# A change to a kernel

A Trainium2 kernel in raw Bass. Each change is traced through the code before it is run; then its result is given, and at the end why.

## The inputs

From the reference program:

~~~python
D_MODEL = 1024
BATCH = 1
SEQ = 1024
DEPTH = 1
DEC_BATCH = 1
DEC_SEQ = 512
PAST_LEN = 128
GRID_W = 64
N_BRANCH = 3
BRANCH_W = D_MODEL // 2
NA_HEAD_DIM = 64
NA_HEADS = BRANCH_W // NA_HEAD_DIM
NA_KH = 8
NA_KW = 16
NA_QC = 16
NA_KB = NA_QC + NA_KW
NA_NCB = GRID_W // NA_QC
DN_HEAD_DIM = 128
DN_HEADS = BRANCH_W // DN_HEAD_DIM
DN_CHUNK = 64
CONV_W = 4
LRU_WIDTH = BRANCH_W
LRU_BLOCKS = 8
LRU_BLOCK_W = LRU_WIDTH // LRU_BLOCKS
LRU_C = 8.0
D_FF = 4 * D_MODEL
SPLIT_SIZES = (3 * BRANCH_W, 3 * BRANCH_W, BRANCH_W, 2 * DN_HEADS, 2 * DN_HEADS, LRU_WIDTH, LRU_WIDTH, N_BRANCH * D_MODEL)
D_IN_PROJ = sum(SPLIT_SIZES)
NORM_EPS = 1e-6
kernel_name = "hybrid_na_gdn_rglru_encoder"
~~~

The reference program's inputs, by name, type and shape:

~~~text
x_prompt: float32 [1, 1024, 1024]
x_sample: float32 [1, 512, 1024]
norm1: float32 [1, 1024]
w_in: float32 [1, 1024, 7696]
na_rpb: float32 [1, 8, 15, 31]
dn_conv_w: float32 [1, 4, 1536]
dn_a_log: float32 [1, 2, 4]
dn_dt_bias: float32 [1, 2, 4]
dn_norm: float32 [1, 128]
lru_conv_w: float32 [1, 4, 512]
lru_conv_b: float32 [1, 512]
lru_w_r: float32 [1, 2, 8, 64, 64]
lru_b_r: float32 [1, 2, 512]
lru_w_i: float32 [1, 2, 8, 64, 64]
lru_b_i: float32 [1, 2, 512]
lru_lam: float32 [1, 2, 512]
w_br: float32 [1, 3, 512, 1024]
w_out: float32 [1, 1024, 1024]
norm2: float32 [1, 1024]
w_mlp1: float32 [1, 1024, 4096]
w_mlp2: float32 [1, 4096, 1024]
norm_f: float32 [1024]
~~~

## The kernel

This version passes the check below. Parts that the changes do not touch are left out, as marked.

~~~python
from contextlib import ExitStack
import concourse.bass as bass
import numpy as np
from concourse import mybir
F32 = mybir.dt.float32
F32R = mybir.dt.float32r
U8 = mybir.dt.uint8
ACT = mybir.ActivationFunctionType
ALU = mybir.AluOpType
AX = mybir.AxisListType
P = 128
D = 1024
KD = D // P
SEG = [(0, 1024), (1024, 512)]
T = 1536
NT = T // P
TB = 512
NTB = T // TB
EPS = 1e-6
BW = 512
# ... lines 21 to 25 left out
NDR = 2 * NA_KH - 1
NDC = 2 * NA_KW - 1
NEG = -1e30
HEADS = 4
# ... lines 30 to 38 left out
N_MIX = 37
N_GATE = 24
def dsl(i, n=1):
    return bass.ds(i * n, n)
class Space:
# ... lines 44 to 52 left out
    def sb(self, name, shape, dt=F32):
        return self.ctx.enter_context(self.nc.sbuf_tensor(f"{self.name}_{name}", [P] + list(shape), dt))
# ... lines 55 to 58 left out
    def ps(self, name, shape):
        return self.ctx.enter_context(self.nc.psum_tensor(f"{self.name}_{name}", [P] + list(shape), F32))
# ... lines 61 to 81 left out
class Chain:
    def __init__(self, eng, sem, i, per):
        self.eng, self.sem, self.i, self.per, self.n = eng, sem, i, per, 0
    def add(self, ins):
        ins.then_inc(self.sem, 1)
        self.n += 1
        return ins
    def link(self, ins):
        self.add(ins)
        self.wait()
    def wait(self):
        self.eng.wait_ge(self.sem, self.i * self.per + self.n)
    def end(self):
        assert self.n == self.per, self.n
# ... lines 96 to 106 left out
NA_COLS = 2 * NA_KW
# ... lines 108 to 111 left out
NA_TYPES = 3
NA_GROUP = 8
NH_PAIR = BW // P
NR = T // GRID
# ... lines 116 to 138 left out
PADW = T + 6
# ... lines 140 to 146 left out
def conv_steps(dve, c, out, xpad, cw, bias=None):
    for j in range(CW):
        for o, (b, n) in zip((0, 1024 + 3), SEG):
            dst, src = out[:, b:b + n], xpad[:, o + j:o + j + n]
# ... lines 151 to 157 left out
def front(nc, sources, gain, w, proj, o_t, conv_w, conv_b, w_r, b_r, w_i, b_i, lam, u_hi, u_lo, ident, ones, rpb, v_mid, near,
          bias_t, g_rows, cols, a_log, dt_bias, dn_w, dn_y):
    CT = BW // P
# ... lines 161 to 179 left out
    NYB = 5
# ... lines 181 to 193 left out
    with Space(nc, "pj") as s:
# ... lines 195 to 199 left out
        bias = s.sb("bias", [2, 2, CT])
# ... lines 201 to 206 left out
        ss, ms, rr, rstd = (s.sb(v, [NT]) for v in ("ss", "ms", "rr", "rstd"))
        dcw, eps = s.sb("dcw", [NDU, CW]), s.sb("eps", [1])
        def placed(shapes):
            with ExitStack() as region:
                return [region.enter_context(nc.sbuf_tensor(f"pj_{name}", [P] + shape, F32)) for name, shape in shapes]
        x, xn, uf, junk = placed([("x", [XR, D]), ("xn", [2, D]), ("uf", [2, KD, P]), ("junk", [D])])
        xpad, xc, gt, ti, a, rt, m, tg, sg, h = placed([("xpad", [PADW])] + [(v, [T]) for v in (
            "xc", "gt", "ti", "a", "rt", "m", "tg", "sg")] + [("h", [2, T])])
        xq, yd, th, sq = (s.sb(v, shape) for v, shape in (("xq", [2, PADW]), ("yd", [NYB, T]), ("th", [T]), ("sq", [2, NTB, TB])))
# ... lines 216 to 235 left out
        chain, conv_chain, conv_done, gates_mm, params_done, exp_ready, exp_done = (s.sem(v) for v in (
# ... lines 237 to 258 left out
        def _(sp):
# ... lines 260 to 296 left out
            def near_run(ty, c, n, at, frm):
                row = NDR * NA_COLS
# ... lines 299 to 310 left out
            def bias_tables(p):
                if p == 2:
                    sp.wait_ge(shut_made, 1)
                    flat = near.rearrange("n c k -> (n c) k")
# ... lines 315 to 441 left out
        def _(act):
# ... lines 443 to 482 left out
            for p in range(1, NSL + 1):
                if is_gate[p - 1]:
# ... lines 485 to 488 left out
                    act.activation(stage[:, b].rearrange("p (a n) -> p a n", a=NTB), acc[:, b * NTB:(b + 1) * NTB], ACT.Tanh,
                                   scale=0.5).then_inc(ev_tanh, 1)
# ... lines 491 to 633 left out
        def _(dve):
# ... lines 635 to 697 left out
            def decays():
                c = Chain(dve, dchain, 0, 7 + LOG1P_STEPS)
                dve.wait_ge(dprm_in, 32)
                dve.wait_ge(a_in, 16)
                c.link(dve.tensor_scalar(ar[r96, :], ar[r96, :], dt[r96, :], None, ALU.add))
                c.link(dve.scalar_tensor_tensor(t1[r96, :], ar[r96, :], -1.0, ar[r96, :], ALU.mult, ALU.max))
                dve.sem_inc(abs_in, 1)
                dve.wait_ge(dexp_done, 1)
                log1p_steps(dve, c, e[r96, :], z[r96, :], z2[r96, :], t1[r96, :])
                c.link(dve.scalar_tensor_tensor(t1[r96, :], ar[r96, :], 0.0, t1[r96, :], ALU.max, ALU.add))
                dve.wait_ge(decay_exp, 1)
                c.link(dve.tensor_scalar(t1[r96, :], t1[r96, :], ea[r96, :], -1.0, ALU.mult, ALU.mult))
                c.add(dve.tensor_tensor_scan(gf[r96, :], ones[r96, :], t1[r96, :], 0.0, ALU.mult, ALU.add))
                c.add(dve.tensor_tensor_scan(gb[r96, ::-1], ones[r96, :], t1[r96, ::-1], 0.0, ALU.mult, ALU.add))
                dve.wait_ge(beta_in, 1)
                c.link(dve.tensor_scalar(br[r96, :], br[r96, :], 1.0, 0.5, ALU.add, ALU.mult))
                dve.sem_inc(sums, 2)
                c.end()
            dve.wait_ge(zeroed, 4)
            for p in range(1, NSL + 1):
# ... lines 718 to 765 left out
                if p == DN0 - 1:
                    dve.wait_ge(dcw_in, 16 * NDU)
                    flat = dcw[:].rearrange("p u j -> p (u j)")
# ... lines 769 to 804 left out
def attention(nc, proj, v_mid, bias_t, o_t, ident, masks):
    U = NH_PAIR * NA_UNITS
    NBB = 4
    NVG = 8
    KMAX = max(na_keys(g)[1] for g in range(NR // NA_GROUP)) * NA_COLS
# ... lines 810 to 823 left out
    with Space(nc, "na") as s:
# ... lines 825 to 827 left out
        scored, biased, exped, recip, normed, turned, copied, mixed, out_done, v_turned, v_copied, seen = (s.sem(x) for x in (
# ... lines 829 to 832 left out
        bias = s.sb("bias", [NBB, 2, KMAX])
# ... lines 834 to 951 left out
        def _(dve):
            for u in range(U + 2):
                if u < U:
# ... lines 955 to 958 left out
                    for h in range(2):
                        if u >= 2:
                            dve.wait_ge(exped, 2 * (u - 2) + h + 1)
                        dve.sem_inc(seen, 1)
# ... lines 963 to 994 left out
        def _(act):
            for u in range(U + 1):
                if u < U:
                    width = unit(u)[-1]
                    for h in range(2):
# ... lines 1000 to 1002 left out
                        act.activation(pr[:, u % 2 * 2 + h, 0:width], sc[:, u % 2 * 2 + h, 0:width], ACT.Exp,
                                       bias=nmax[:, 2 * u + h:2 * u + h + 1], scale=-1.0,
                                       accum_out=rsum[:, 2 * u + h:2 * u + h + 1]).then_inc(exped, 1)
                m = u - 1
                if m >= 0:
                    width = unit(m)[-1]
                    for h in range(2):
                        act.wait_ge(turned, 2 * m + h + 1)
# ... lines 1011 to 1026 stand in the diff
        for d in range(2):
            blocks = work[:].rearrange("p (c two m) -> p c two m", two=2, m=m)[:, :, 1 - d]
            pool.wait_ge(chain, n)
            pool.memset(work[:], 0.0).then_inc(chain, 1)
            pool.wait_ge(chain, n + 1)
            pool.memset(blocks, 1.0).then_inc(chain, 1)
            keep(n + 2, blocks, [[-2 * m, P // (2 * m)], [0, m]], -d * m, 1)
            keep(n + 3, blocks, [[2 * m, P // (2 * m)], [0, m]], m - 1 + d * m, -1)
            pool.wait_ge(chain, n + 4)
            pool.tensor_copy(join[:, v, d], work[:]).then_inc(chain, 1)
# ... lines 1037 to 1078 stand in the diff
        four = lambda a: a.rearrange("p (a n) -> p a n", n=P)
# ... lines 1080 to 1097 stand in the diff
            sp.dma_start(nw[:], norm_w.rearrange("(p a) -> p a", a=1)).then_inc(S["prm_in"], 16)
            def load_y(h):
                if h >= 2:
                    sp.wait_ge(S["new_mm"], (h - 1) * 24)
                    sp.wait_ge(S["qd"], (h - 1) * 2)
# ... lines 1103 to 1111 stand in the diff
                sp.wait_ge(S["out_done"], i + 1)
                sp.dma_start(flat(o_t[dsl(i + HEADS)].rearrange("a p n -> p a n")), oc[0]).then_inc(S["stored"], 16)
            load_g(0)
# ... lines 1115 to 1124 stand in the diff
            store(HEADS - 2)
            load_z(HEADS - 1)
            store(HEADS - 1)
            sp.wait_ge(S["prm_in"], 16)
            sp.wait_ge(S["stored"], 16 + 16 * HEADS)
        @block.gpsimd
# ... lines 1131 to 1158 stand in the diff
                act.wait_ge(S["osum"], h + 1)
                act.activation(th[:], oc[0], ACT.Square).then_inc(S["osq"], 1)
# ... lines 1161 to 1184 stand in the diff
                def turned(k):
                    act.wait_ge(S["t_mm"], i * NTR + k + 1)
                    act.copy(tn[:, k % 6], ps[:, 4 + 2 * (k % 2)]).then_inc(S["t_ev"], 1)
                for k in range(NS):
                    act.wait_ge(S["s_mm"], i * NS + k + 1)
                    if k == 0:
                        act.wait_ge(S["amat"], i * 12 + 12)
# ... lines 1192 to 1199 stand in the diff
                    last.then_inc(S["s_ev"], 1)
                    if T_LAG <= k < NTR + T_LAG:
                        turned(k - T_LAG)
                    u = k + 2 * NTB
                    if i and u == OUT_AT["squares"]:
# ... lines 1205 to 1226 stand in the diff
        @block.tensor
        def _(pe):
            def lengths(bank, col0, squares):
                for t in range(NT):
                    last = pe.matmul(ps[:, bank, 0, col0 + t:col0 + t + 1], squares[:, t * P:(t + 1) * P], ones[:, 0:1],
                                     start=True, stop=True)
                return last
            def out_lengths(h):
                pe.wait_ge(S["osq"], h + 1)
                lengths(3, 0, th).then_inc(S["oss"], 1)
            def out_spread(h, tb, bank):
                pe.wait_ge(S["odiag"], h + 1)
# ... lines 1239 to 1273 stand in the diff
                    for j in range(4):
                        last = pe.transpose(ps[:, 4 + 2 * (n % 2), j], am[:, n, j], ident[:])
                    last.then_inc(S["u_mm"], 1)
                pe.wait_ge(S["at_ev"], i * 6 + 6)
                for step in range(NS + T_LAG):
                    if step < NS:
                        k, n = step, step % 6
                        if k < 6:
                            pe.wait_ge(S["u_ev"], i * VT + k + 1)
                        else:
                            pe.wait_ge(S["t_ev"], i * NTR + k - 5)
                        if k >= 2:
                            pe.wait_ge(S["s_ev"], i * NS + k - 1)
                        for j in range(4):
                            if k < SMALL:
                                for r in halves:
                                    last = pe.matmul(ps[r, k % 2, j, r], at[:, n, j, r], tn[:, n, j, r], start=True, stop=True,
# ... lines 1291 to 1296 left out
                    if U_LAG <= step < NS + U_LAG:
# ... lines 1298 to 1300 left out
                        pe.wait_ge(S["u_ev"], i * VT + 6 + k - 1)
                        for j in range(4):
                            if k < SMALL:
                                for r in halves:
                                    last = pe.matmul(ps[r, 5 + 2 * (k % 2), j, r], sbuf_s[k % 4][:, j, r], un[:, n, j, r], start=True,
                                                     stop=True, tile_position=(0, r.start))
                            else:
                                a, b = halves[1 - UN[n][1]], halves[UN[n][1]]
# ... lines 1309 to 1314 stand in the diff
                            out_spread(i - 1, OUT_AT["spread"].index(6 + k), 3)
                    if T_LAG <= step < NTR + T_LAG:
                        k = step - T_LAG
                        n = k % 6
                        pe.wait_ge(S["u_ev"], i * VT + 6 + k + 1)
                        if k >= 2:
                            pe.wait_ge(S["t_ev"], i * NTR + k - 1)
                        for j in range(4):
                            last = pe.transpose(ps[:, 4 + 2 * (k % 2), j], un[:, n, j], ident[:])
# ... lines 1324 to 1351 stand in the diff
        @block.vector
        def _(dve):
            def out_sum(h):
                dve.wait_ge(S["o_ev"], h * 24 + 24)
                dve.tensor_tensor(oc[0], oc[0], oc[1], ALU.add).then_inc(S["osum"], 1)
            def out_mean(h):
                dve.wait_ge(S["oss"], h + 1)
                dve.tensor_scalar(oms[:], ps[:, 3, 0, 0:NT], 1.0 / P, EPS, ALU.mult, ALU.add).then_inc(S["omean"], 1)
                dve.wait_ge(S["omean"], h + 1)
                dve.reciprocal(orr[:], oms[:]).then_inc(S["orr"], 1)
            def out_diag(h):
                dve.wait_ge(S["oroot"], h + 1)
                dve.tensor_tensor(diag, ident[:].unsqueeze(1).to_broadcast([P, NT, P]),
                                  ors[:].unsqueeze(2).to_broadcast([P, NT, P]), ALU.mult).then_inc(S["odiag"], 1)
            def out_norm(h, tb, bank):
                dve.wait_ge(S["obc"], NTB * h + tb + 1)
                dve.scalar_tensor_tensor(three(oc[0])[:, tb], three(oc[0])[:, tb], nw[:], flat(ps[:, bank]),
                                         ALU.mult, ALU.mult).then_inc(S["onorm"], 1)
            def out_gate(h):
# ... lines 1371 to 1422 stand in the diff
                        d, bank = UN[n][1], 5 + 2 * (n % 2)
                        wide = [P, 4, P]
                        if v == 0:
                            dve.copy_predicated(tn[:, n], join[:, v, 1 - d].unsqueeze(1).to_broadcast(wide), am[:, n])
# ... lines 1427 to 1432 stand in the diff
                            if u == OUT_AT["mean"]:
                                out_mean(i - 1)
                            if u == OUT_AT["diag"]:
                                out_diag(i - 1)
                            if u in OUT_AT["norm"]:
# ... lines 1438 to 1458 stand in the diff
                    out_diag(i)
                    for tb in range(NTB):
                        out_norm(i, tb, tb)
# ... lines 1462 to 1470 stand in the diff
        if _step < SEG[_g][1] // P:
            K_OF[(_step, _j)] = len(K_OF)
K_DN = 1 + 7 + 1
def merge_project(nc, proj, o_t, w_br, w_out, x_tm, under_x, rows):
    NB = 3
    KB = BW // P
    NH = D // TB
    TPB = TB // P
# ... lines 1479 to 1483 left out
    with Space(nc, "mo") as s:
        held = s.sb("held", [2 * KB, T], F32R)
# ... lines 1486 to 1490 left out
        ps = s.ps("ps", [8, TB])
        w_in = [s.sem(f"w_in{b}") for b in range(3)]
        o_in = [s.sem(f"o_in{b}") for b in range(4)]
        g_in = [s.sem(f"g_in{b}") for b in range(3)]
        x_in = [s.sem(f"x_in{b}") for b in range(NT)]
# ... lines 1496 to 1525 left out
        def _(sp):
            def load_w(sl):
# ... lines 1528 to 1534 left out
                else:
                    n = rd % NH
                    sp.dma_start(w_raw[:, sl % 3], w_out[c * P:(c + 1) * P, n * TB:(n + 1) * TB]).then_inc(w_in[sl % 3], 16)
            def load_o(q):
# ... lines 1539 to 1544 left out
                sp.dma_start(stage[:, q % 4], o_t[ORDER[br] * KB + k, :, sl]).then_inc(o_in[q % 4], 16)
# ... lines 1546 to 1688 left out
def mlp(nc, w1, w2, x_tm, gain2, gainf, outs, ident):
# ... lines 1690 to 1695 left out
    with Space(nc, "m") as s:
# ... lines 1697 to 1704 left out
        ss, ms, rr, rstd = (s.sb(x, [2 * NT]) for x in ("ss", "ms", "rr", "rstd"))
        ps = s.ps("ps", [8, TB])
# ... lines 1707 to 1914 left out
        def _(dve):
# ... lines 1916 to 1926 left out
            def low_v(tile):
# ... lines 1928 to 1930 left out
                dve.tensor_tensor(v_lo[:, :, sl], turn_bank(bk, j), v_hi[:, :, sl].bitcast(F32), ALU.subtract).then_inc(v_lo_done, 1)
# ... lines 1932 to 1943 left out
            for gg in range(GG):
# ... lines 1945 to 1957 left out
                for q in range(NQ):
# ... lines 1959 to 1961 left out
                    dve.tensor_tensor(xt, ps2[:, q % 4], xt, ALU.add).then_inc(added, 1)
# ... lines 1963 to 1979 left out
def trunk(nc, outs, x_prompt, x_sample, norm1, w_in, na_rpb, dn_conv_w, dn_a_log, dn_dt_bias, dn_norm, lru_conv_w,
          lru_conv_b, lru_w_r, lru_b_r, lru_w_i, lru_b_i, lru_lam, w_br, w_out, norm2, w_mlp1, w_mlp2, norm_f):
    with ExitStack() as whole:
        def scratch(name, shape):
            return nc.dram_tensor(name, shape, F32, kind="Internal").ap()
        proj = scratch("proj", (N_MIX + N_GATE, P, T))
        o_t = scratch("o_t", (3 * BW // P, P, T))
        v_mid = scratch("v_mid", (NH_PAIR, P, T))
        near = scratch("rpb_near", (8 * NA_TYPES, NA_QC, NDR * NA_COLS))
        bias_t = [scratch(f"rpb_bias{g}", (8 * NA_TYPES, P, na_keys(g)[1] * NA_COLS)) for g in range(NR // NA_GROUP)]
        dn_y = scratch("dn_y", (HEADS, 3, P, T))
        g_rows = scratch("g_rows", (4 * HEADS, T))
        ident = whole.enter_context(nc.sbuf_tensor("ident", [P, P], F32))
        ones = whole.enter_context(nc.sbuf_tensor("ones", [P, P], F32))
        constants(nc, ident, ones)
        rows = [x_prompt[0, t * P:(t + 1) * P, :] for t in range(8)] + [x_sample[0, t * P:(t + 1) * P, :] for t in range(4)]
        cols = whole.enter_context(nc.sbuf_tensor("cols", [P, HEADS, 4, NT], F32))
        with ExitStack() as held:
            u_hi = held.enter_context(nc.sbuf_tensor("u_hi", [P, KD, T], F32R))
            u_lo = held.enter_context(nc.sbuf_tensor("u_lo", [P, KD, T], F32R))
            front(nc, rows, norm1[0], w_in[0], proj, o_t, lru_conv_w[0], lru_conv_b[0], lru_w_r[0], lru_b_r[0],
# ... lines 2001 to 2011 stand in the diff
            merge_project(nc, proj, o_t, w_br[0], w_out[0], x_tm, under_x, rows)
            dst = [outs[0][0, t * P:(t + 1) * P, :] for t in range(8)] + [outs[1][0, t * P:(t + 1) * P, :] for t in range(4)]
            mlp(nc, w_mlp1[0], w_mlp2[0], x_tm, norm2[0], norm_f, dst, ident)
_INS = ['x_prompt', 'x_sample', 'norm1', 'w_in', 'na_rpb', 'dn_conv_w', 'dn_a_log', 'dn_dt_bias', 'dn_norm', 'lru_conv_w',
# ... lines 2016 to 2018 left out
def kernel(**inputs):
# ... lines 2020 to 2029 left out
    outs = [nc.dram_tensor(f"out_{i}_dram", shape, _mybir.dt.float32, kind="ExternalOutput").ap()
# ... lines 2031 to 2034 left out
~~~

## The check

Each version is built for the chip and then run in the instruction-level simulator with its race detector on. The run must end, and the outputs must be finite and agree with the reference within bounds. A version can fail by a data race, a semaphore race, a deadlock, NaN or inf, wrong values, a read of memory that it has not written, or a refusal by the build. The simulator fills memory that was never written with NaN and refuses most reads of bytes that still belong to an earlier tile. The race detector takes semaphore waits and drains, with what follows from them, as order. Queue order serves between TensorE's matmuls and transposes, except in the row-tile case below; on another engine it does not order a compute instruction's write after an earlier compute instruction's read, whatever the distance. It also counts as data races, when nothing orders them, two engines on one PSUM bank and 32-partition quadrant, reads included; two matmuls from different row tiles of one tiling mode into one bank and quadrant; and two Pool instructions in which different Q7 cores both read or both write the same 16 partitions, the cores being counted from each operand's start partition. A wait on an engine's compute instruction covers its earlier compute instructions. Most reads of SBUF or PSUM bytes last written under another tensor's name are refused, padding included.

## Change 1, to the kernel above

~~~diff
--- before.py
+++ after.py
@@ -1011,16 +1011,16 @@
                         if m >= 2:
                             act.wait_ge(mixed, m - 1)
                         act.copy(pt[:, m % 2 * 2 + h, 0:width], ps_t[:, h, 0:width]).then_inc(copied, 1)
-def delta_masks(pool, chain, work, neg_strict, incl, join):
-    def keep(n, tile, pattern, base, step):
+def delta_masks(pool, chain, work, strict, incl, join):
+    def keep(n, tile, pattern, base, step, fill=0.0):
         pool.wait_ge(chain, n)
-        pool.affine_select(out=tile, in_=tile, compare_op=ALU.is_ge, fill=0.0, base=base, pattern=pattern,
+        pool.affine_select(out=tile, in_=tile, compare_op=ALU.is_ge, fill=fill, base=base, pattern=pattern,
                            channel_multiplier=step).then_inc(chain, 1)
     n = 0
-    for tile, value, col, row, base in ((neg_strict[:, 0], -1.0, -1, 1, -1), (neg_strict[:, 1], -1.0, 1, -1, -1),
-                                        (incl[:, 0], 1.0, 1, -1, 0), (incl[:, 1], 1.0, -1, 1, 0)):
-        pool.memset(tile, value).then_inc(chain, 1)
-        keep(n + 1, tile, [[col, P]], base, row)
+    for tile, fill, col, row, base in ((strict[:, 0], -NEG, -1, 1, -1), (strict[:, 1], -NEG, 1, -1, -1),
+                                       (incl[:, 0], NEG, 1, -1, 0), (incl[:, 1], NEG, -1, 1, 0)):
+        pool.memset(tile, 0.0).then_inc(chain, 1)
+        keep(n + 1, tile, [[col, P]], base, row, fill)
         n += 2
     for v in range(LEVELS):
         m = 2 ** v
@@ -1037,42 +1037,50 @@
             n += 5
     pool.wait_ge(chain, n)
 DCHAINS = [(d, g) for g in range(len(SEG)) for d in range(2)]
+STEPS = SEG[0][1] // P
+BOTH = SEG[1][1] // P
 ZTANH_AT, GATE_AT = 31, 35
 OUT_AT = {"sum": 3, "squares": 8, "lengths": 9, "mean": 12, "root": 13, "diag": 14, "spread": (15, 17, 19),
           "norm": (16, 18, 20), "gate": 22}
+EG_AT, QD_AT = (24, 27), (29, 33)
+SMALL_AT, CEXP_AT = 37, 39
+TURN_AT = (6, 8, 10, 22, 24, 26)
+TOKEN_AT = ((7, 8), (9, 10), (11, 13), (23, 24), (25, 26), (27, 28))
 UNITS = LEVELS * 2 * NTB
 NS = UNITS - 2 * NTB
 NTR = NS - 2 * NTB
 U_LAG, T_LAG = 2, 4
+UN_ORDER = (0, 3, 4, 5, 1, 2)
 def deltanet(nc, proj, dn_y, g_rows, cols, masks, o_t, norm_w, ident, ones):
-    neg_strict, incl, join = masks
+    strict, incl, join = masks
     UN = [(tg, d) for tg in range(NTB) for d in range(2)]
     with Space(nc, "dn") as s:
         names = ("y_in0", "y_in1", "z_in", "g_in", "prm_in", "stored", "out_done", "chain",
-                 "kt_mm", "kt_ev", "cols_in", "cexp", "eg", "qd", "gram", "ediff", "dexp", "dmask", "amat", "u0",
+                 "kt_mm", "kt_ev", "cols_in", "cexp", "eg", "qd", "gram", "masked", "dexp", "amat", "u0",
                  "s_mm", "s_ev", "u_mm", "u_ev", "t_mm", "t_ev", "ks", "r", "new_mm", "new_ev", "o_mm", "o_ev", "st_mm", "st_ev",
                  "osum", "osq", "oss", "omean", "orr", "oroot", "odiag", "obc", "onorm", "zt", "gated", "at_ev", "s0", "seen", "pool_seen")
         S = {x: s.sem(x) for x in names}
         y2 = s.sb("yn", [2, 3, T])
-        th = s.sb("th", [T])
+        with nc.sbuf_tensor("dn_th", [P, T], F32) as th:
+            pass
+        st = s.sb("st", [4, P])
+        rb, nb = s.sb("rb", [4, P]), s.sb("nb", [4, P])
         oz = s.sb("oz", [3, T])
-        gbc = s.sb("gbc", [2, T])
-        qd = s.sb("qd", [2, T])
+        gq = s.sb("gq", [2, 2, T])
         kd = s.sb("kd", [2, NT, P])
         bv = s.sb("bv", [2, NT, P])
+        qk2 = s.sb("qk", [2, 2 * NTB, 4, P])
         am = s.sb("am", [2 * NTB, 4, P])
         at = s.sb("at", [2 * NTB, 4, P])
         un = s.sb("un", [2 * NTB, 4, P])
         tn = s.sb("tn", [2 * NTB, 4, P])
-        qk = s.sb("qk", [2 * NTB, 4, P])
         dd = s.sb("dd", [4, 4, P])
+        ss = s.sb("ss", [4, 4, P])
         nw = s.sb("nw", [1])
-        col = s.sb("col", [4, NT])
-        cx = s.sb("cx", [6, NT])
-        ncol = s.sb("ncol", [2, NT])
+        col2 = s.sb("col", [2, 4, NT])
+        ncol2 = s.sb("ncol", [2, 4, NT])
+        cx2 = s.sb("cx", [2, 6, NT])
         oms, orr, ors = (s.sb(v, [NT]) for v in ("oms", "orr", "ors"))
-        st = s.sb("st", [4, P])
-        rb, nb = s.sb("rb", [4, P]), s.sb("nb", [4, P])
         ps = s.ps("ps", [8, 4, P])
         flat = lambda a: a.rearrange("p a n -> p (a n)")
         three = lambda a: a.rearrange("p (a n) -> p a n", a=NTB)
@@ -1080,18 +1088,19 @@
         oc = [oz[:, 0], oz[:, 1]]
         zt = oz[:, 2]
         diag = am[:, 0:NTB].rearrange("p a b n -> p (a b) n")
-        sbuf_s = [dd[:, j] for j in range(4)]
+        sbuf_s = [ss[:, j] for j in range(4)]
         block = s.block()
         EGL = {0: 4, 1: 5}
         VT = LEVELS * 2 * NTB
-        def glast(d):
-            g4 = gbc[:, d].rearrange("p (t n) -> p t n", n=P)
-            return g4[:, :, P - 1] if d == 0 else g4[:, :, 0]
         SMALL = NS - 2 * NTB
         halves = (slice(0, 64), slice(64, P))
         def live_chains(step):
             return [(j, d, SEG[g][0] // P + (step if d == 0 else SEG[g][1] // P - 1 - step))
                     for j, (d, g) in enumerate(DCHAINS) if step < SEG[g][1] // P]
+        def o_bank(step, j):
+            return j if step < BOTH else 2 + j
+        def done(i, step, j):
+            return i * 24 + K_OF[(step, j)] + 1
         @block.sync
         def _(sp):
             sp.sem_inc(S["stored"], 16)
@@ -1103,9 +1112,11 @@
                 for n in (1, 2, 0):
                     sp.dma_start(y2[:, h % 2, n], dn_y[h, n]).then_inc(S[f"y_in{h % 2}"], 16)
             def load_g(h):
+                if h >= 2:
+                    sp.wait_ge(S["o_mm"], (h - 1) * 24)
                 for d in range(2):
                     row = g_rows[bass.ds(h + d * (2 * HEADS + HEADS), 1), :]
-                    sp.dma_start(gbc[:, d], row.to_broadcast([P, T])).then_inc(S["g_in"], 16)
+                    sp.dma_start(gq[:, h % 2, d], row.to_broadcast([P, T])).then_inc(S["g_in"], 16)
             def load_z(h):
                 sp.dma_start(zt, flat(proj[dsl(h + TILE_Z)].rearrange("a p n -> p a n"))).then_inc(S["z_in"], 16)
             def store(i):
@@ -1115,10 +1126,10 @@
             load_y(0)
             load_z(0)
             for i in range(HEADS - 1):
+                if i == 0:
+                    sp.wait_ge(S["g_in"], 32)
+                load_g(i + 1)
                 load_y(i + 1)
-                sp.wait_ge(S["amat"], i * 12 + 12)
-                sp.wait_ge(S["eg"], i * 2 + 2)
-                load_g(i + 1)
                 if i:
                     store(i - 1)
                     load_z(i)
@@ -1131,28 +1142,34 @@
         def _(pool):
             def reset(buf, n):
                 pool.tensor_copy(buf[:, n], ident[:].unsqueeze(1).to_broadcast([P, 4, P])).then_inc(S["u0"], 1)
-            def decays(i):
-                for n, (tg, d) in enumerate(UN):
-                    pool.wait_ge(S["dexp"], i * 12 + 2 * n + 2)
-                    b = n % 2
-                    for a, mask in ((2 * b, neg_strict), (2 * b + 1, incl)):
-                        pool.tensor_tensor(dd[:, a], dd[:, a], mask[:, d].unsqueeze(1).to_broadcast([P, 4, P]),
-                                           ALU.mult).then_inc(S["dmask"], 1)
-            for n in range(2 * NTB):
-                reset(un, n)
-                reset(tn, n)
-            for i in range(HEADS - 1):
-                decays(i)
-                pool.wait_ge(S["u_mm"], i * VT + VT)
-                pool.wait_ge(S["u_ev"], i * VT + VT)
-                pool.sem_inc(S["pool_seen"], 1)
-                for n in range(2 * NTB):
+            def masked(i, n):
+                tg, d = UN[n]
+                b = n % 2
+                if n == 0:
+                    pool.wait_ge(S["g_in"], i * 32 + 32)
+                if i or n >= 2:
+                    pool.wait_ge(S["amat"], i * 12 + 2 * (n - 2) + 2)
+                for a, mask in ((2 * b, strict), (2 * b + 1, incl)):
+                    pool.sem_inc(S["pool_seen"], 1)
+                    pool.tensor_tensor(dd[:, a], four(gq[:, i % 2, d, tg * TB:(tg + 1) * TB]),
+                                       mask[:, d].unsqueeze(1).to_broadcast([P, 4, P]), ALU.add).then_inc(S["masked"], 1)
+            for i in range(HEADS):
+                masked(i, 0)
+                masked(i, 1)
+                if i:
+                    pool.wait_ge(S["u_mm"], i * VT)
+                    pool.wait_ge(S["u_ev"], i * VT)
+                for n in range(NTB):
                     reset(tn, n)
-                pool.wait_ge(S["new_mm"], i * 24 + 24)
-                pool.sem_inc(S["pool_seen"], 1)
-                for n in range(2 * NTB):
+                masked(i, 2)
+                for n in range(NTB, 2 * NTB):
+                    reset(tn, n)
+                for n in range(3, 2 * NTB):
+                    masked(i, n)
+                for n in UN_ORDER:
+                    if i:
+                        pool.wait_ge(S["new_mm"], (i - 1) * 24 + (4 * BOTH if n in UN_ORDER[:4] else 24))
                     reset(un, n)
-            decays(HEADS - 1)
         @block.scalar
         def _(act):
             def out_squares(h):
@@ -1161,24 +1178,24 @@
             def out_root(h):
                 act.wait_ge(S["orr"], h + 1)
                 act.activation(ors[:], orr[:], ACT.Sqrt).then_inc(S["oroot"], 1)
+            def column_exp(i):
+                act.wait_ge(S["cols_in"], i + 1)
+                act.activation(flat(cx2[:, i % 2]), flat(cx2[:, i % 2]), ACT.Exp).then_inc(S["cexp"], 1)
+            def prepare(i, part):
+                if part >= 2 * NTB:
+                    return
+                n = part
+                tg, d = UN[n]
+                b = n % 2
+                if n == 0:
+                    act.wait_ge(S["cols_in"], i + 1)
+                for q, (sign, bias) in enumerate(((-1.0, col2), (1.0, ncol2))):
+                    act.wait_ge(S["masked"], i * 12 + 2 * n + q + 1)
+                    for j in range(4):
+                        t = 4 * tg + j
+                        act.activation(dd[:, 2 * b + q, j], dd[:, 2 * b + q, j], ACT.Exp, bias=bias[:, i % 2, d, t:t + 1],
+                                       scale=sign).then_inc(S["dexp"], 1)
             def main(i, more):
-                act.wait_ge(S["cols_in"], i + 1)
-                act.activation(flat(cx[:]), flat(cx[:]), ACT.Exp).then_inc(S["cexp"], 1)
-                act.wait_ge(S["g_in"], i * 32 + 32)
-                for d in range(2):
-                    act.activation(qd[:, d], gbc[:, d], ACT.Exp).then_inc(S["eg"], 1)
-                for n, (tg, d) in enumerate(UN):
-                    b = n % 2
-                    if n >= 2:
-                        act.wait_ge(S["amat"], i * 12 + 2 * (n - 2) + 2)
-                    for sign, a, bias in ((1.0, 2 * b, ncol), (-1.0, 2 * b + 1, col)):
-                        for j in range(4):
-                            t = 4 * tg + j
-                            act.activation(dd[:, a, j], gbc[:, d, t * P:(t + 1) * P], ACT.Relu, bias=bias[:, d, t:t + 1],
-                                           scale=sign).then_inc(S["ediff"], 1)
-                    for a in (2 * b, 2 * b + 1):
-                        act.wait_ge(S["ediff"], i * 48 + 8 * n + 4 + 4 * (a - 2 * b))
-                        act.activation(flat(dd[:, a]), flat(dd[:, a]), ACT.Exp, scale=-1.0).then_inc(S["dexp"], 1)
                 for n in range(2 * NTB):
                     act.wait_ge(S["u_mm"], i * VT + n + 1)
                     act.copy(at[:, n], ps[:, 4 + 2 * (n % 2)]).then_inc(S["at_ev"], 1)
@@ -1192,8 +1209,7 @@
                     if k >= 4:
                         act.wait_ge(S["u_mm"], i * VT + 6 + k - 3)
                     if k < SMALL:
-                        for r in halves:
-                            last = act.copy(sbuf_s[k % 4][r, :, r], ps[r, k % 2, :, r])
+                        last = act.copy(sbuf_s[k % 4], ps[:, k % 2])
                     else:
                         a, b = halves[1 - UN[k % 6][1]], halves[UN[k % 6][1]]
                         last = act.copy(sbuf_s[k % 4][a, :, b], ps[a, k % 2, :, b])
@@ -1205,22 +1221,38 @@
                         out_squares(i - 1)
                     if i and u == OUT_AT["root"]:
                         out_root(i - 1)
+                    if u in EG_AT:
+                        d = EG_AT.index(u)
+                        act.wait_ge(S["masked"], i * 12 + 12)
+                        act.wait_ge(S["cols_in"], i + 1)
+                        act.activation(gq[:, i % 2, d], gq[:, i % 2, d], ACT.Exp).then_inc(S["eg"], 1)
                     if u == ZTANH_AT:
                         act.wait_ge(S["z_in"], i * 16 + 16)
                         act.activation(th[:], zt, ACT.Tanh, scale=0.5).then_inc(S["zt"], 1)
+                    if u == CEXP_AT and more:
+                        column_exp(i + 1)
                 act.wait_ge(S["stored"], i * 16 + 16)
-                for step in range(8):
+                if more:
+                    prepare(i + 1, 0)
+                for step in range(STEPS):
                     for j, d, t in live_chains(step):
-                        act.wait_ge(S["new_mm"], i * 24 + K_OF[(step, j)] + 1)
+                        act.wait_ge(S["new_mm"], done(i, step, j))
                         if step:
-                            act.wait_ge(S["st_mm"], i * 24 + K_OF[(step - 1, j)] + 1)
-                        act.copy(nb[:, j], ps[:, 4 + j, 0]).then_inc(S["new_ev"], 1)
+                            act.wait_ge(S["st_mm"], done(i, step - 1, j))
+                        act.copy(nb[:, j], ps[:, j, 1]).then_inc(S["new_ev"], 1)
                     for j, d, t in live_chains(step):
-                        act.wait_ge(S["o_mm"], i * 24 + K_OF[(step, j)] + 1)
-                        act.copy(oc[d][:, t * P:(t + 1) * P], ps[:, 4 + j, 1]).then_inc(S["o_ev"], 1)
+                        act.wait_ge(S["o_mm"], done(i, step, j))
+                        if step < BOTH:
+                            act.wait_ge(S["st_ev"], done(i, step, j))
+                        act.copy(oc[d][:, t * P:(t + 1) * P], ps[:, o_bank(step, j), 3]).then_inc(S["o_ev"], 1)
+                    if more:
+                        prepare(i + 1, step + 1)
                 if not more:
                     out_squares(i)
                     out_root(i)
+            column_exp(0)
+            for part in range(STEPS):
+                prepare(0, part)
             for i in range(HEADS - 1):
                 main(i, True)
             main(HEADS - 1, False)
@@ -1239,35 +1271,29 @@
                 if bank == 3 and tb:
                     pe.wait_ge(S["onorm"], NTB * h + tb)
                 pe.matmul(flat(ps[:, bank]), ones[:], flat(am[:, tb]), start=True, stop=True).then_inc(S["obc"], 1)
+            def token_major(i, n):
+                if n:
+                    pe.wait_ge(S["kt_ev"], i * 12 + 2 * n)
+                for j in range(4):
+                    t = 4 * (n // 2) + j
+                    last = pe.transpose(ps[:, 2, j], y2[:, i % 2, 1 + n % 2, t * P:(t + 1) * P], ident[:])
+                last.then_inc(S["kt_mm"], 1)
+            def gram(i, tg):
+                if tg == 0:
+                    pe.wait_ge(S[f"y_in{i % 2}"], i // 2 * 48 + 48)
+                if tg == 2:
+                    pe.wait_ge(S["amat"], i * 12 + 4)
+                for n, mov in enumerate((1, 0)):
+                    for j in range(4):
+                        sl = slice((4 * tg + j) * P, (4 * tg + j + 1) * P)
+                        last = pe.matmul(ps[:, 4 + 2 * (tg % 2) + n, j], y2[:, i % 2, 1, sl], y2[:, i % 2, mov, sl], start=True, stop=True)
+                last.then_inc(S["gram"], 1)
             def main(i, more):
-                yn = y2[:, i % 2]
-                pe.wait_ge(S[f"y_in{i % 2}"], i // 2 * 48 + 48)
-                if i:
-                    pe.wait_ge(S["o_ev"], i * 24)
-                    pe.wait_ge(S["st_ev"], i * 24)
-                def token_major(n):
-                    if n >= 4:
-                        pe.wait_ge(S["kt_ev"], i * 12 + 2 * (n - 4) + 2)
-                    for j in range(4):
-                        t = 4 * (n // 2) + j
-                        last = pe.transpose(ps[:, 4 + n % 4, j], yn[:, 1 + n % 2, t * P:(t + 1) * P], ident[:])
-                    last.then_inc(S["kt_mm"], 1)
-                for n in range(4):
-                    token_major(n)
-                for tg in range(NTB):
-                    if tg:
-                        pe.wait_ge(S["amat"], i * 12 + 4 * tg)
-                    for n, mov in enumerate((1, 0)):
-                        for j in range(4):
-                            sl = slice((4 * tg + j) * P, (4 * tg + j + 1) * P)
-                            last = pe.matmul(ps[:, n, j], yn[:, 1, sl], yn[:, mov, sl], start=True, stop=True)
-                    last.then_inc(S["gram"], 1)
-                    if tg == 0:
-                        for n in range(4, 2 * NTB):
-                            token_major(n)
                 for n in range(2 * NTB):
                     pe.wait_ge(S["amat"], i * 12 + 12)
-                    pe.wait_ge(S["kt_ev"], i * 12 + 12)
+                    if i and n == 0:
+                        pe.wait_ge(S["o_ev"], i * 24)
+                        pe.wait_ge(S["st_ev"], i * 24)
                     if n >= 2:
                         pe.wait_ge(S["u_ev"], i * VT + n - 1)
                         pe.wait_ge(S["at_ev"], i * 6 + n - 1)
@@ -1309,6 +1335,8 @@
                                 last = pe.matmul(ps[b, 5 + 2 * (k % 2), j, a], sbuf_s[k % 4][:, j, b], un[:, n, j, a], start=True,
                                                  stop=True, tile_position=(0, b.start))
                         last.then_inc(S["u_mm"], 1)
+                        if 6 + k in TURN_AT:
+                            token_major(i, TURN_AT.index(6 + k))
                         if i and 6 + k == OUT_AT["lengths"]:
                             out_lengths(i - 1)
                         if i and 6 + k in OUT_AT["spread"]:
@@ -1324,28 +1352,42 @@
                         last.then_inc(S["t_mm"], 1)
                 pe.wait_ge(S["u_ev"], i * VT + VT)
                 pe.wait_ge(S["s_ev"], i * NS + NS)
+                pe.wait_ge(S["kt_ev"], i * 12 + 12)
+                if more:
+                    gram(i + 1, 0)
+                    gram(i + 1, 1)
                 pe.wait_ge(S["s0"], i + 1)
                 pe.wait_ge(S["qd"], i * 2 + 2)
-                for step in range(8):
+                for step in range(STEPS):
                     live = live_chains(step)
                     for j, d, t in live:
                         if step:
-                            pe.wait_ge(S["st_ev"], i * 24 + K_OF[(step - 1, j)] + 1)
-                        pe.matmul(ps[:, j, 0], yn[:, 1, t * P:(t + 1) * P], st[:, j], start=True, stop=True).then_inc(S["ks"], 1)
+                            pe.wait_ge(S["st_ev"], done(i, step - 1, j))
+                            if step <= BOTH:
+                                pe.wait_ge(S["o_ev"], done(i, step - 1, j))
+                        pe.matmul(ps[:, j, 0], y2[:, i % 2, 1, t * P:(t + 1) * P], st[:, j], start=True, stop=True).then_inc(S["ks"], 1)
                     for j, d, t in live:
-                        pe.wait_ge(S["r"], i * 24 + K_OF[(step, j)] + 1)
-                        if step:
-                            pe.wait_ge(S["o_ev"], i * 24 + K_OF[(step - 1, j)] + 1)
-                        pe.matmul(ps[:, 4 + j, 0], un[:, 2 * (t // 4) + d, t % 4], rb[:, j], start=True, stop=True).then_inc(S["new_mm"], 1)
+                        pe.wait_ge(S["r"], done(i, step, j))
+                        pe.matmul(ps[:, j, 1], un[:, 2 * (t // 4) + d, t % 4], rb[:, j], start=True, stop=True).then_inc(S["new_mm"], 1)
                     for j, d, t in live:
-                        pe.wait_ge(S["new_ev"], i * 24 + K_OF[(step, j)] + 1)
-                        pe.matmul(ps[:, j, 1], kd[:, d, t], nb[:, j], start=True, stop=True).then_inc(S["st_mm"], 1)
-                        pe.matmul(ps[:, 4 + j, 1], st[:, j], qd[:, d, t * P:(t + 1) * P], start=True, stop=False)
-                        pe.matmul(ps[:, 4 + j, 1], nb[:, j], qk[:, 2 * (t // 4) + d, t % 4], start=False, stop=True).then_inc(S["o_mm"], 1)
+                        pe.wait_ge(S["new_ev"], done(i, step, j))
+                        pe.matmul(ps[:, j, 2], kd[:, d, t], nb[:, j], start=True, stop=True).then_inc(S["st_mm"], 1)
+                        if step == BOTH:
+                            pe.wait_ge(S["o_ev"], done(i, step - 1, 2 + j))
+                            pe.wait_ge(S["st_ev"], done(i, step - 1, 2 + j))
+                        if step > BOTH:
+                            pe.wait_ge(S["o_ev"], done(i, step - 1, j))
+                        o = ps[:, o_bank(step, j), 3]
+                        pe.matmul(o, st[:, j], gq[:, i % 2, d, t * P:(t + 1) * P], start=True, stop=False)
+                        pe.matmul(o, nb[:, j], qk2[:, i % 2, 2 * (t // 4) + d, t % 4], start=False, stop=True).then_inc(S["o_mm"], 1)
+                    if more and step == 2:
+                        gram(i + 1, 2)
                 if not more:
                     out_lengths(i)
                     for tb in range(NTB):
                         out_spread(i, tb, tb)
+            for tg in range(NTB):
+                gram(0, tg)
             for i in range(HEADS - 1):
                 main(i, True)
             main(HEADS - 1, False)
@@ -1371,52 +1413,48 @@
                 dve.wait_ge(S["onorm"], NTB * h + NTB)
                 dve.wait_ge(S["gated"], h + 1)
                 dve.scalar_tensor_tensor(oc[0], oc[0], 0.5, zt, ALU.mult, ALU.mult).then_inc(S["out_done"], 1)
-            def main(i, more):
-                c = Chain(dve, S["chain"], i, K_DN)
-                yn = y2[:, i % 2]
-                c.link(dve.tensor_copy(col[:], cols[:, bass.ds(i, 1)].rearrange("p a k t -> p (a k) t")))
+            def columns(i, c):
+                col, ncol, cx = col2[:, i % 2], ncol2[:, i % 2], cx2[:, i % 2]
+                c.link(dve.tensor_copy(col, cols[:, bass.ds(i, 1)].rearrange("p a k t -> p (a k) t")))
                 dve.wait_ge(S["g_in"], i * 32 + 32)
-                c.add(dve.tensor_scalar(ncol[:], col[:, 0:2], -1.0, None, ALU.mult))
+                c.add(dve.tensor_scalar(ncol, col, -1.0, None, ALU.mult))
                 for d in range(2):
+                    g4 = gq[:, i % 2, d].rearrange("p (t n) -> p t n", n=P)
+                    glast = g4[:, :, P - 1] if d == 0 else g4[:, :, 0]
                     c.add(dve.tensor_copy(cx[:, d], col[:, d]))
-                    c.add(dve.tensor_tensor(cx[:, 2 + d], glast(d), col[:, d], ALU.subtract))
-                    c.add(dve.tensor_copy(cx[:, 4 + d], glast(d)))
+                    c.add(dve.tensor_tensor(cx[:, 2 + d], glast, col[:, d], ALU.subtract))
+                    c.add(dve.tensor_copy(cx[:, 4 + d], glast))
                 c.wait()
                 dve.sem_inc(S["cols_in"], 1)
-                def amat(n):
-                    tg, d = UN[n]
-                    b = n % 2
-                    dve.wait_ge(S["dmask"], i * 12 + 2 * n + 2)
-                    dve.wait_ge(S["gram"], i * NTB + tg + 1)
-                    for j in range(4):
-                        last = dve.scalar_tensor_tensor(am[:, n, j], ps[:, 0, j], col[:, 2 + d, 4 * tg + j:4 * tg + j + 1],
-                                                        dd[:, 2 * b, j], ALU.mult, ALU.mult)
-                    last.then_inc(S["amat"], 1)
-                    dve.tensor_tensor(qk[:, n], ps[:, 1], dd[:, 2 * b + 1], ALU.mult).then_inc(S["amat"], 1)
-                def token_major(n):
-                    dve.wait_ge(S["kt_mm"], i * 6 + n + 1)
-                    tg = n // 2
-                    for d in range(2):
-                        fac = cx[:, 2 + d, 4 * tg:4 * tg + 4] if n % 2 == 0 else col[:, 2 + d, 4 * tg:4 * tg + 4]
-                        dst = (kd, bv)[n % 2]
-                        dve.tensor_tensor(dst[:, d, 4 * tg:4 * tg + 4], ps[:, 4 + n % 4], fac.unsqueeze(2).to_broadcast([P, 4, P]),
-                                          ALU.mult).then_inc(S["kt_ev"], 1)
-                dve.wait_ge(S["cexp"], i + 1)
-                c.link(dve.scalar_tensor_tensor(cx[:, 0:2], col[:, 2:4], -1.0, cx[:, 0:2], ALU.mult, ALU.mult))
-                dve.wait_ge(S[f"y_in{i % 2}"], i // 2 * 48 + 48)
-                for n in range(2 * NTB):
-                    token_major(n)
-                    if n % 3 == 1:
-                        d = n // 3
-                        dve.wait_ge(S["eg"], i * 2 + d + 1)
-                        dve.tensor_tensor(qd[:, d], qd[:, d], yn[:, 0], ALU.mult).then_inc(S["qd"], 1)
-                    amat(n)
-                dve.memset(st[:], 0.0).then_inc(S["s0"], 1)
-                dve.wait_ge(S["u0"], i * 12 + 12)
+            def amat(i, n):
+                tg, d = UN[n]
+                b = n % 2
+                dve.wait_ge(S["gram"], i * NTB + tg + 1)
+                dve.wait_ge(S["dexp"], i * 48 + 8 * n + 4)
+                for j in range(4):
+                    last = dve.scalar_tensor_tensor(am[:, n, j], ps[:, 4 + 2 * (tg % 2), j], ncol2[:, i % 2, 2 + d, 4 * tg + j:4 * tg + j + 1],
+                                                    dd[:, 2 * b, j], ALU.mult, ALU.mult)
+                last.then_inc(S["amat"], 1)
+                dve.wait_ge(S["dexp"], i * 48 + 8 * n + 8)
+                dve.tensor_tensor(qk2[:, i % 2, n], ps[:, 5 + 2 * (tg % 2)], dd[:, 2 * b + 1], ALU.mult).then_inc(S["amat"], 1)
+            def token_major(i, n, d):
+                dve.wait_ge(S["kt_mm"], i * 6 + n + 1)
+                tg = n // 2
+                fac = (cx2, col2)[n % 2][:, i % 2, 2 + d, 4 * tg:4 * tg + 4]
+                dve.tensor_tensor((kd, bv)[n % 2][:, d, 4 * tg:4 * tg + 4], ps[:, 2], fac.unsqueeze(2).to_broadcast([P, 4, P]),
+                                  ALU.mult).then_inc(S["kt_ev"], 1)
+            def prepare(i, part, c):
+                if part == 0:
+                    dve.wait_ge(S["cexp"], i + 1)
+                    c.link(dve.scalar_tensor_tensor(cx2[:, i % 2, 0:2], col2[:, i % 2, 2:4], -1.0, cx2[:, i % 2, 0:2], ALU.mult, ALU.mult))
+                if part < 2 * NTB:
+                    amat(i, part)
+            def main(i, more, c, nxt):
                 for v in range(LEVELS):
                     for n in range(2 * NTB):
                         if v == 0:
                             dve.wait_ge(S["at_ev"], i * 6 + n + 1)
+                            dve.wait_ge(S["u0"], i * 12 + max(UN_ORDER.index(x) for x in range(n + 1)) + 7)
                         else:
                             dve.wait_ge(S["u_mm"], i * VT + v * 6 + n + 1)
                         dve.sem_inc(S["seen"], 1)
@@ -1427,6 +1465,9 @@
                         dve.copy_predicated(un[:, n], join[:, v, d].unsqueeze(1).to_broadcast(wide),
                                             at[:, n] if v == 0 else ps[:, bank]).then_inc(S["u_ev"], 1)
                         u = v * 2 * NTB + n
+                        for a in range(2 * NTB):
+                            if u in TOKEN_AT[a]:
+                                token_major(i, a, TOKEN_AT[a].index(u))
                         if i:
                             if u == OUT_AT["sum"]:
                                 out_sum(i - 1)
@@ -1438,21 +1479,31 @@
                                 out_norm(i - 1, OUT_AT["norm"].index(u), 3)
                             if u == OUT_AT["gate"]:
                                 out_gate(i - 1)
+                        if u in QD_AT:
+                            d = QD_AT.index(u)
+                            dve.wait_ge(S["eg"], i * 2 + d + 1)
+                            dve.tensor_tensor(gq[:, i % 2, d], gq[:, i % 2, d], y2[:, i % 2, 0], ALU.mult).then_inc(S["qd"], 1)
                         if u == GATE_AT:
                             dve.wait_ge(S["zt"], i + 1)
                             dve.scalar_tensor_tensor(zt, th[:], 1.0, zt, ALU.add, ALU.mult).then_inc(S["gated"], 1)
+                        if u == SMALL_AT and more:
+                            columns(i + 1, nxt)
+                dve.wait_ge(S["gated"], i + 1)
+                dve.memset(st[:], 0.0).then_inc(S["s0"], 1)
                 dve.wait_ge(S["s0"], i + 1)
-                for step in range(8):
+                for step in range(STEPS):
                     live = live_chains(step)
                     for j, d, t in live:
-                        dve.wait_ge(S["ks"], i * 24 + K_OF[(step, j)] + 1)
+                        dve.wait_ge(S["ks"], done(i, step, j))
                         if step:
-                            dve.wait_ge(S["new_mm"], i * 24 + K_OF[(step - 1, j)] + 1)
-                        dve.scalar_tensor_tensor(rb[:, j], ps[:, j, 0], cx[:, d, t:t + 1], bv[:, d, t], ALU.mult, ALU.add).then_inc(S["r"], 1)
+                            dve.wait_ge(S["new_mm"], done(i, step - 1, j))
+                        dve.scalar_tensor_tensor(rb[:, j], ps[:, j, 0], cx2[:, i % 2, d, t:t + 1], bv[:, d, t], ALU.mult, ALU.add).then_inc(S["r"], 1)
+                    if more:
+                        prepare(i + 1, step, nxt)
                     for j, d, t in live:
-                        dve.wait_ge(S["st_mm"], i * 24 + K_OF[(step, j)] + 1)
-                        dve.wait_ge(S["o_mm"], i * 24 + K_OF[(step, j)] + 1)
-                        dve.scalar_tensor_tensor(st[:, j], st[:, j], cx[:, EGL[d], t:t + 1], ps[:, j, 1], ALU.mult, ALU.add).then_inc(S["st_ev"], 1)
+                        dve.wait_ge(S["st_mm"], done(i, step, j))
+                        dve.wait_ge(S["o_mm"], done(i, step, j))
+                        dve.scalar_tensor_tensor(st[:, j], st[:, j], cx2[:, i % 2, EGL[d], t:t + 1], ps[:, j, 2], ALU.mult, ALU.add).then_inc(S["st_ev"], 1)
                 if not more:
                     out_sum(i)
                     out_mean(i)
@@ -1462,9 +1513,13 @@
                     out_gate(i)
                 c.end()
             dve.wait_ge(S["prm_in"], 16)
+            chains = [Chain(dve, S["chain"], i, K_DN) for i in range(HEADS)]
+            columns(0, chains[0])
+            for part in range(STEPS):
+                prepare(0, part, chains[0])
             for i in range(HEADS - 1):
-                main(i, True)
-            main(HEADS - 1, False)
+                main(i, True, chains[i], chains[i + 1])
+            main(HEADS - 1, False, chains[HEADS - 1], None)
 K_OF = {}
 for _step in range(8):
     for _j, (_d, _g) in enumerate(DCHAINS):
@@ -2001,11 +2056,11 @@
                   lru_w_i[0], lru_b_i[0], lru_lam[0], u_hi, u_lo, ident, ones, na_rpb[0], v_mid, near, bias_t, g_rows, cols, dn_a_log[0], dn_dt_bias[0],
                   dn_conv_w[0], dn_y)
         with ExitStack() as held:
-            neg_strict = held.enter_context(nc.sbuf_tensor("neg_strict", [P, 2, P], F32))
+            strict = held.enter_context(nc.sbuf_tensor("strict", [P, 2, P], F32))
             incl = held.enter_context(nc.sbuf_tensor("incl", [P, 2, P], F32))
             join = held.enter_context(nc.sbuf_tensor("join", [P, LEVELS, 2, P], U8))
-            attention(nc, proj, v_mid, bias_t, o_t, ident, (neg_strict, incl, join))
-            deltanet(nc, proj, dn_y, g_rows, cols, (neg_strict, incl, join), o_t, dn_norm[0], ident, ones)
+            attention(nc, proj, v_mid, bias_t, o_t, ident, (strict, incl, join))
+            deltanet(nc, proj, dn_y, g_rows, cols, (strict, incl, join), o_t, dn_norm[0], ident, ones)
         with nc.sbuf_tensor("under_x", [P, 2 * BW // P, T], F32R) as under_x:
             pass
         with nc.sbuf_tensor("x_tm", [P, NT, D], F32) as x_tm:
~~~

### Trace

1. Diff, in order.
- `delta_masks`: `strict` and `incl` become additive masks (0 or ±1e30); `chain` counts are unchanged.
- Constants: `EG_AT`, `QD_AT`, `TURN_AT`, `TOKEN_AT`, `UN_ORDER`, `BOTH` = 512/128 = 4, `STEPS` = 8.
- Buffers: `th` is freed at once and followed by `st`, `rb`, `nb`; `gq` replaces `gbc` and `qd`; `qk2`, `col2`, `ncol2`, `cx2` are doubled; `ss` is new and `sbuf_s` moves from `dd` to `ss`.
- sync: `load_g` runs one head ahead.
- Pool: adds masks to `gq` into `dd` (`masked`), and resets `tn` and `un` (`u0`).
- ACT: `prepare`, `column_exp`, the `EG_AT` exp, a full-tile copy into `sbuf_s` for `k < SMALL`, and new banks in the recurrence.
- PE: `gram` goes to banks 4 to 7, `token_major` to bank 2, the recurrence to banks 0 to 3.
- DVE: `columns`, `amat`, `token_major` and `prepare` are split and moved.
- `trunk`: `strict` is renamed.

2. Masks. `strict` keeps 0 or fills +1e30, then `exp(-(g+1e30)+col)` = 0. `incl` fills -1e30, then `exp(g-1e30-col)` = 0. Kept entries give `exp(col-g)` and `exp(g-col)`, the two former exponents without the Relu. The sign formerly in `neg_strict` now comes from `ncol2[:, ., 2+d]`. `ncol` is widened to four rows, so rows 2 and 3 are written. The arithmetic closes.

3. Space, in bytes per partition. `y2` 36864, `st`+`rb`+`nb` 6144, `oz` 18432, `gq` 24576, `kd` and `bv` 24576, `qk2` 24576, `am`, `at`, `un`, `tn` 49152, `dd` and `ss` 16384: 200704. The small tiles add 4+384+384+576+144 = 1492. Outside: `ident`, `ones` 1024, `cols` 768, masks 2048, `join` 7·2·128 = 1792. The sum is 207828 against about 208 KiB, so it fits.

4. Overlay of `th` (6144 bytes) with `st`, `rb`, `nb` (3·2048). Can a read meet the other name? `out_squares(i-1)` writes all of `th` after `wait_ge(S["osum"], h + 1)`. DVE raised that after its last `st_ev`, which waited on `o_mm`, so PE has finished with `st` and `nb`. PE reads `th` after `osq`. Tanh at u=31 overwrites it after `orr`, which follows `oss`; `gated` reads it. Then `dve.wait_ge(S["gated"], i + 1)` stands before `dve.memset(st[:], 0.0)`. `rb` and `nb` are written per chain before their matmuls. These lines order the overlay.

5. `chain` count: `columns` gives 1+1+6 = 8 and `prepare` part 0 gives one more, 9 = `K_DN`. `u0`: six `tn` resets, then `un` in `UN_ORDER`; n=0 waits for 0+7 and n=1 for index 4+7 = 11, the fifth `un` reset. This matches.

6. Prologue in head 0. PE `gram(0,0)` writes banks 4 and 5, `gram(0,1)` banks 6 and 7, and `gram(0,2)` waits for `amat` 4 and reuses 4 and 5. Pool `masked(0,2)` waits for `amat` 2, and DVE `amat(0,0)` needs `dexp` 4 then 8, supplied by ACT `prepare(0,0)` from `masked` 1 and 2. The cycle advances. The Pool's earlier `tn` resets need nothing in head 0.

7. Who has written banks 0 and 1 under `dn_ps` when the level loop starts in head 0? The old code ran `pe.matmul(ps[:, n, j], ...)` for n = 0, 1, which filled both banks on all 128 partitions and all columns. The new `gram` writes `ps[:, 4 + 2 * (tg % 2) + n, j]`: banks 4 to 7. The transposes of `am` write `ps[:, 4 + 2 * (n % 2), j]`: banks 4 and 6. `token_major` writes bank 2. None of these touches bank 0 or 1.

8. First trip of the level loop, k=0, i=0. PE runs `for r in halves: last = pe.matmul(ps[r, k % 2, j, r], at[:, n, j, r], tn[:, n, j, r], ...)`. For each j it writes partitions 0-63 × columns 0-63 and partitions 64-127 × columns 64-127 of bank 0. The off-diagonal blocks stay untouched. Flag `start=True` clears bits, not data, and writes nothing there: the Trainium skill's PSUM page says that only the bits of the region are cleared.

9. ACT then waits `s_mm` ≥ 1 and `amat` ≥ 12, and now runs `last = act.copy(sbuf_s[k % 4], ps[:, k % 2])`. Operand `ps[:, 0]` is the whole bank. It includes `ps[0:64, 0, j, 64:128]` and `ps[64:128, 0, j, 0:64]`. The removed lines copied `ps[r, k % 2, :, r]` only, exactly the written blocks. The new read thus takes bytes that no `dn` instruction has written; they are either fresh or last written under the attention phase's PSUM name.

10. Could another write slip in first? `SMALL` = 36-6 = 30, so k=0 takes the small branch, and the full-partition writes of banks 0 and 1 occur only in the recurrence (`ps[:, j, 0]`, `[.., 1]`, `[.., 2]`, and `o_bank` with slot 3). That comes after the level loop of head 0. The PE lines 1291 to 1296 are left out, but they follow the small branch's matmul, which is printed with `r` slices. From head 1 on the banks are full of finite values; head 0 is the one without cover. k=1 repeats the same in bank 1.

11. Would the values matter if the read were let through? The `u` matmul contracts over all partitions, `sbuf_s[k % 4][:, j, r]` against `un[:, n, j, r]`, and a NaN times the zero half of `un` gives NaN. The read itself comes first.

12. Remaining places. `gq` overwritten by exp at u=24 and 27 waits for `masked` 12 and `cols_in`, which cover the Pool and DVE readers. `load_g(h)` for h ≥ 2 waits for `o_mm` (h-1)·24, the last reader of that half. At step 4, `o_bank` becomes 2+j; chains 2 and 3 have ended, and PE waits for their `o_ev` and `st_ev` of step 3. In steps 0 to 3, ACT waits for `st_ev` before it reads `o` in bank j, so DVE has left the bank; PE waits for both before the next step's `ks`. No fault shows here.

13. Ranking: the one finding is the full-bank ACT copy in head 0, certain on every schedule, met at k=0 before any output is formed. It should appear as a refused read of PSUM that this tensor never wrote. NaN further on would be its consequence. The forecast is a failed check by an unwritten read.

Verdict before the run: it reads memory that it has not written, or goes out of bounds (chance of passing: 4 in 100).

### Result

The version read memory that it had not written, or went out of bounds.

~~~text
RuntimeError: Attempt to read data for psum tensor dn_ps (id: 6) accessed memory that's potentially conflicting with
  - pj_acc (line 60, 
~~~

## Trying a fix

Step 9 found this fault. The refused `dn_ps` read is the whole-bank `act.copy(sbuf_s[k % 4], ps[:, k % 2])`; some of the unwritten corners still belong to `pj_acc`, an earlier PSUM tensor of the `pj` space. The message is cut after line 60.

~~~diff
--- before.py
+++ after.py
@@ -1515,4 +1515,6 @@
             dve.wait_ge(S["prm_in"], 16)
             chains = [Chain(dve, S["chain"], i, K_DN) for i in range(HEADS)]
+            for bank in range(2):
+                dve.memset(ps[:, bank], 0.0)
             columns(0, chains[0])
             for part in range(STEPS):
~~~

Zeros fill banks 0 and 1 before DVE raises `amat`; PE waits for `amat` 12 before its first level matmul, so the memsets are ordered without a new count or space. Keeping the whole-tile copy also fills the new `ss`, whose corners a return to half copies would leave as NaN for the `u` matmul. The prologue's PE work uses banks 4 to 7. A race hidden behind this read remains the main risk. Chance of passing: 77 in 100.

The patched version passed the check.

The run confirms that claiming banks 0 and 1 removes the refusal; the patched version was not run on a chip. The patch cures the fault and gives up no part of the change, with no new wait. The forecast's reason against half copies, "would leave as NaN", is not right: the `u` matmul's read of corners that `ss` had not written, or that were last written under another tensor's name, would be refused instead. That alternative was not run.

## Why change 1 failed

The deciding rule, that most reads of bytes last written under another tensor's name are refused, comes from the check's description. Before the change two things protected these lines: the copy took `ps[r, k % 2, :, r]` only, and `gram` filled banks 0 and 1 through `ps[:, n, j]`.

On a chip (not run) the copy would take leftover values. `un` starts as identity and stays block-diagonal in these levels, so finite leftovers are multiplied by zero. Harm would need a leftover NaN or inf; from this run's earlier phases finite values are likely.

The trace in hindsight. The forecast before the run was right, by the right cause. Steps 7 and 8, with the finding of step 9 that the copy takes blocks which no `dn` instruction has written, decided it.

Two steps hold a false statement. Step 10 says that full-partition writes of banks 0 and 1 occur only in the recurrence; the last head's `out_spread(i, tb, tb)` writes them whole too, but later still, so its conclusion for head 0 stands. Step 9 says the bytes "are either fresh or last written under the attention phase's PSUM name"; the message names a tensor of the `pj` space, which `front` opens.

The counts hold on recount: 207828 bytes, `K_DN` = 9, `SMALL` = 30, and `u0` thresholds 7 and 11. Step 10 touched left-out lines and rested on the printed slices instead. The patched version, which adds only the two memsets, settles for the simulator the doubts closed in steps 2 to 6 and 12.

To carry over. When a copy out of PSUM is widened from written blocks to a whole bank, or an earlier full-bank producer moves to other banks, check for the first iteration that every byte of the read was written under the current tensor's name.
